# A change to a kernel

A Trainium2 kernel in raw Bass. Each change is traced through the code before it is run; then its result is given, and at the end why.

## The inputs

From the reference program:

~~~python
D_MODEL = 1024
BATCH = 1
SEQ = 1024
DEPTH = 1
GLA_HEADS = 4
GLA_DK = 64
GLA_DV = 128
GLA_RANK = 16
GLA_TAU = 16.0
GLA_CHUNK = 16
DIFF_HEADS = 4
DIFF_DH = 64
DIFF_DV = 2 * DIFF_DH
Q_BLOCK = 128
ALIBI_MAX_BIAS = 8.0
D_FF = 2816
EPS = 1e-6
N_BRANCH = 2
N_MOD = 9
GLA_KW = GLA_HEADS * GLA_DK
GLA_VW = GLA_HEADS * GLA_DV
DIFF_QW = DIFF_HEADS * 2 * DIFF_DH
DIFF_VW = DIFF_HEADS * DIFF_DV
IN_SIZES = (GLA_KW, GLA_KW, GLA_VW, GLA_VW, GLA_RANK, DIFF_QW, DIFF_QW, DIFF_VW, N_BRANCH * D_MODEL)
IN_COLS = GLA_KW * 2 + GLA_VW * 2 + GLA_RANK + DIFF_QW * 2 + DIFF_VW + N_BRANCH * D_MODEL
kernel_name = "hybrid_gla_diffattn_macaron_adaln"
_drawn_inputs = setup_inputs
def setup_inputs(seed: int = 0) -> dict:
    key = jax.random.key(seed)
    ks = jax.random.split(key, 24)
    L, D = DEPTH, D_MODEL
    nrm = jax.random.normal
    def gain(k, n):
        return 1.0 + 0.02 * nrm(k, (L, n), jnp.float32)
    return {
        "x": nrm(ks[0], (BATCH, SEQ, D), jnp.float32),
        "c": nrm(ks[1], (BATCH, D), jnp.float32),
        "w_ada": nrm(ks[2], (L, D, N_MOD * D), jnp.float32) * (0.5 * D ** -0.5),
        "b_ada": 0.02 * nrm(ks[3], (L, N_MOD * D), jnp.float32),
        "ffn1_norm": gain(ks[4], D),
        "ffn1_w_in": nrm(ks[5], (L, D, 2 * D_FF), jnp.float32) * D ** -0.5,
        "ffn1_w_out": nrm(ks[6], (L, D_FF, D), jnp.float32) * D_FF ** -0.5,
        "mix_norm": gain(ks[7], D),
        "w_in": nrm(ks[8], (L, D, IN_COLS), jnp.float32) * D ** -0.5,
        "gla_alpha_w2": nrm(ks[9], (L, GLA_RANK, GLA_KW), jnp.float32) * GLA_RANK ** -0.5,
        "gla_alpha_b": 0.1 * nrm(ks[10], (L, GLA_KW), jnp.float32),
        "gla_head_norm": gain(ks[11], GLA_DV),
        "diff_lq1": 0.1 * nrm(ks[12], (L, DIFF_DH), jnp.float32),
        "diff_lk1": 0.1 * nrm(ks[13], (L, DIFF_DH), jnp.float32),
        "diff_lq2": 0.1 * nrm(ks[14], (L, DIFF_DH), jnp.float32),
        "diff_lk2": 0.1 * nrm(ks[15], (L, DIFF_DH), jnp.float32),
        "diff_head_norm": gain(ks[16], DIFF_DV),
        "w_branch_a": nrm(ks[17], (L, GLA_VW, D), jnp.float32) * GLA_VW ** -0.5,
        "w_branch_b": nrm(ks[18], (L, DIFF_VW, D), jnp.float32) * DIFF_VW ** -0.5,
        "w_out": nrm(ks[19], (L, D, D), jnp.float32) * D ** -0.5,
        "ffn2_norm": gain(ks[20], D),
        "ffn2_w_in": nrm(ks[21], (L, D, 2 * D_FF), jnp.float32) * D ** -0.5,
        "ffn2_w_out": nrm(ks[22], (L, D_FF, D), jnp.float32) * D_FF ** -0.5,
        "final_norm": 1.0 + 0.02 * nrm(ks[23], (D,), jnp.float32),
    }
def setup_inputs(seed=0):
    import zlib
    import numpy as np
    out = dict(_drawn_inputs(seed))
    spreads = {}
    factors = {'b_ada': 2.951,
     'ffn1_norm': 8.0,
     'mix_norm': 8.0,
     'gla_alpha_b': 8.0,
     'gla_head_norm': 23.342,
     'diff_lq1': 7.387,
     'diff_lk1': 3.125,
     'diff_lq2': 64.0,
     'diff_lk2': 6.233,
     'diff_head_norm': 64.0,
     'ffn2_norm': 30.442,
     'final_norm': 8.42}
    for name, (base, spread) in spreads.items():
        noise = np.random.default_rng([zlib.crc32(name.encode()), seed]).standard_normal(out[name].shape)
        drawn = base * np.exp(spread * noise) if base else spread * noise
        out[name] = __import__('jax').numpy.asarray(drawn.astype(out[name].dtype))
    for name, factor in factors.items():
        out[name] = (out[name] * factor).astype(out[name].dtype)
    return out
~~~

## The kernel

This version passes the check below. Parts that the changes do not touch are left out, as marked.

~~~python
import numpy as np
import concourse.bass as bass
from concourse import mybir
from contextlib import ExitStack
import itertools
F32 = mybir.dt.float32
F32R = mybir.dt.float32r
I32 = mybir.dt.int32
ALU = mybir.AluOpType
ACT = mybir.ActivationFunctionType
AX = mybir.AxisListType
P = 128
D = 1024
S = 1024
KT = D // P
TT = S // P
HALF = S // 2
# ... lines 18 to 23 left out
N_MOD = 9
SLOTS = 3
HS_SLOTS = 2 * SLOTS
TILE_HS = 7 * (FT - CLASSIC)
DOWN_STEPS = 7 * PAIRS
FFN_HS = 8 + TILE_HS + DOWN_STEPS
GLA_H, GLA_DK, GLA_DV, GLA_RANK, GLA_TAU = 4, 64, 128, 16, 16.0
DIFF_H, DIFF_DH, DIFF_DV, ALIBI = 4, 64, 128, 8.0
# ... lines 32 to 41 left out
EC = (LEVELS + 2) * P
U_GA, U_GQ, U_GK, U_GV = 0, 1, 3, 5
U_HEAD, U_BRANCH = 9, 25
U_OUT = U_BRANCH + 12
# ... lines 46 to 59 left out
H_B00, H_B10, H_T2, H_T1, H_T3, H_B11, H_T4 = range(7)
# ... lines 61 to 66 stand in the diff
                     ("final_norm", KT), ("c", KT), ("gla_head_norm", 1), ("diff_head_norm", 1)):
# ... lines 68 to 70 left out
def build_program(nc, a, out):
    ctx = ExitStack()
    with ctx:
        def sb(name, shape, dt=F32):
            return ctx.enter_context(nc.sbuf_tensor(name, shape, dt))
        def sem(name):
            return ctx.enter_context(nc.semaphore(name))
        ident = sb("ident", [P, P])
        ones = sb("ones", [P, P])
        vec = sb("vec", [P, P])
        vecT = sb("vecT", [P, P])
        mod = sb("mod", [P, N_MOD * KT])
        scale_c = sb("scale_c", [P, 3, KT])
        gate_c = sb("gate_c", [P, 2, KT])
        dsh = sb("dsh", [P, 2, 4])
        c_act = sb("c_act", [P, KT])
        eps_c = sb("eps_c", [P, 1])
        lams = sb("lams", [P, 6])
# ... lines 89 to 94 left out
        x_rs = sb("x_rs", [P, TT])
# ... lines 96 to 100 left out
        w_hi = sb("w_hi", [P, SLOTS, D], F32R)
        w_lo = sb("w_lo", [P, SLOTS, D], F32R)
        def stage():
            return ExitStack()
        def at(st_, name, shape, dt=F32):
            return st_.enter_context(nc.sbuf_tensor(name, shape, dt))
        FRONT = 18 * 1024
        with stage() as st_:
# ... lines 109 to 119 stand in the diff
            root_diag = at(st_, "root_diag", [P, TT, P])
            sq_out = at(st_, "sq_out", [P, D])
        with stage() as st_:
            at(st_, "pad_un", [P, (FRONT + 32 * 1024) // 4])
            unf = at(st_, "unf", [P, 4, 4, HALF])
# ... lines 125 to 180 left out
        rstd = [ffn_rstd, mix_rstd, ffn_rstd, ffn_rstd]
# ... lines 182 to 187 left out
        def un_place(n, hf, k):
            return (unm if n == 1 else unf)[:, hf + 2 * (k // 4), k % 4, :]
        def block_of(hf, kappa):
            if hf == 0:
                return b_low[:, kappa, 0], b_low[:, kappa, 1]
            both = t4 if kappa == 0 else b11
            return both[:, 0], both[:, 1]
        def u_place(n, hf, k):
            if n == 1:
                return u_hi[:, hf, k, :], u_lo[:, hf, k, :]
            hi, lo = block_of(hf, k // 4)
            return hi[:, k % 4, :], lo[:, k % 4, :]
# ... lines 200 to 252 left out
        ps = [ctx.enter_context(nc.psum_tensor(f"ps{i}", [P, HALF], F32)) for i in range(8)]
        def fm(name):
            return vecT[:, ROWS[name][0]:ROWS[name][1]]
# ... lines 256 to 258 left out
        vecT_ready = sem("vecT_ready")
        c_ready = sem("c_ready")
        x_in = [sem(f"x_in{j}") for j in range(TT // 2)]
        x_t = sem("x_t")
        h_act = sem("h_act")
        ada_in = [sem(f"ada_in{j}") for j in range(KT)]
        ada_used = sem("ada_used")
        quarter_in, QUARTER_BASE = ada_in[:7], (32, 32, 32, 32, 32, 32, 32)
        quarter_rest = [sem(f"quarter_rest{j}") for j in range(2)]
        block_done, BLOCK_BASE = vec_t, 1
        h_dve = sem("h_dve")
# ... lines 270 to 282 stand in the diff
        hs_ready = sem("hs_ready")
        hs_used = sem("hs_used")
        combined = sem("combined")
        classic_done = sem("classic_done")
# ... lines 287 to 293 left out
        ada_sum = sem("ada_sum")
        mod_ready = sem("mod_ready")
        scale_ready = sem("scale_ready")
# ... lines 297 to 305 left out
        rstd_ready = sem("rstd_ready")
        un_ready = sem("un_ready")
        uhi_ready = sem("uhi_ready")
        un2_ready = sem("un2_ready")
        ulo_dve = sem("ulo_dve")
        ulo_pool = sem("ulo_pool")
# ... lines 312 to 381 left out
        lam_s = sem("lam_s")
        lam_ps = sem("lam_ps")
        lam_e = sem("lam_e")
# ... lines 385 to 397 left out
        gate_kept = sem("gate_kept")
# ... lines 399 to 405 stand in the diff
        o_dve = sem("o_dve")
        diag_ready = sem("diag_ready")
        o_stored = sem("o_stored")
        block = ctx.enter_context(nc.Block())
# ... lines 410 to 459 left out
        X_BANK = (0, 1, 4, 5)
        GAIN_BANK = (5, 6, 7, 4)
        Z_BANK = (2, 3, 6, 7)
        def x_copied(engine, i):
            if i < TT and i % 2:
# ... lines 465 to 473 stand in the diff
                   [(hf, k) for hf in range(2) for k in range(LATE, KT)], by_product]
# ... lines 475 to 482 left out
        def add_count(n, hf, k):
            return (n - 1) * 2 * (KT - 1) + added(n).index((hf, k)) + 1
        def ms_bank(n, hf):
            if n == 1:
# ... lines 487 to 497 stand in the diff
            return min(HALF, (i + 1) * P - cc * HALF)
        def half(hf):
            return slice(hf * HALF, (hf + 1) * HALF)
        def tile(t):
            return slice(t * P, (t + 1) * P)
# ... lines 503 to 509 left out
        def k_products(eng, t, c, levels):
            for l in levels:
# ... lines 512 to 521 stand in the diff
            return ada_acc
        def tile_hs(f, t):
            return f * FFN_HS + 8 + 7 * (t - CLASSIC)
# ... lines 525 to 561 left out
        def weight_sum(engine, f, n, odd):
# ... lines 563 to 576 left out
            elif which == Q_S1:
                engine.tensor_tensor(q2, q2, q3, ALU.add).then_inc(done, 1)
            else:
                engine.wait_ge(done, sum_count(f, Q_S2, k))
# ... lines 581 to 587 stand in the diff
            j = n % 4
# ... lines 589 to 661 left out
        def narrow(w, part=0):
# ... lines 663 to 677 left out
        def _(sp):
# ... lines 679 to 692 left out
            def gate_col(f, slot, t, freed):
                ffn_columns(f, slot, bass.ds(t * P, P), freed)
            def up_col(f, slot, t, freed):
                ffn_columns(f, slot, bass.ds(D_FF + t * P, P), freed)
# ... lines 697 to 703 stand in the diff
            def hidden_out(f, t):
# ... lines 705 to 717 left out
            def down(f):
# ... lines 719 to 741 left out
                for i in range(10, DOWN_STEPS):
                    hidden_in(f, i)
                    if i == 12:
# ... lines 745 to 754 stand in the diff
                    sp.wait_ge(half_used, i - 1)
                k, c = q // 2, q % 2
                sp.dma_start(ada_half[:, c, :], a["w_ada"][0][k * P:(k + 1) * P, bass.ds(m * D + c * HALF, HALF)]
# ... lines 758 to 766 stand in the diff
# ... lines 767 to 785 left out
            for t in range(TT):
                sp.dma_start(x_tile[t], a["x"][0][t * P:(t + 1) * P, :]).then_inc(x_in[t // 2], 16)
                if t == 3:
                    for name, (r0, r1) in ROWS.items():
                        src = a[name] if name in ("final_norm",) else a[name][0]
# ... lines 791 to 799 stand in the diff
                columns(u, w, slice(c, c + P))
# ... lines 801 to 891 left out
        def _(pool):
# ... lines 893 to 948 left out
            def classic_low(f, c):
                pool.wait_ge(hs_high, 8 * f + 2 * c + 2)
                slot_low(c % SLOTS).then_inc(hs_ready, 2)
# ... lines 952 to 955 left out
            def adds(n, first=0, last=2 * KT):
                for hf, k in SQUARES[n][first:last]:
# ... lines 958 to 963 left out
                    nc.gpsimd.tensor_tensor(rstd[n][hf], rstd[n][hf], sq_b[n][c % 2], ALU.add).then_inc(sq_used, 1)
            def lows(n, hf, ks):
                for k in ks:
# ... lines 967 to 983 stand in the diff
                                            ALU.subtract).then_inc(w_split, 1)
                    lows(n, 0, (1,))
                    unit_low(1)
                    lows(n, 0, (3, 5))
                    split_unit(U_GQ + 1)
                    lows(n, 0, (7,))
                    pool.wait_ge(mod_ready, N_MOD - 1)
                    pool.wait_ge(x_ready, DOWN_STEPS)
                    nc.gpsimd.memset(low, 1.0).then_inc(low_init, 1)
                else:
                    adds(n, 0, 14)
                    classic_low(1, 0)
                    lows(n, 0, (1,))
# ... lines 997 to 1005 stand in the diff
                nc.gpsimd.tensor_tensor(lo, t_raw_place(q, what, i), hi.bitcast(F32), ALU.subtract).then_inc(tlo_pool, 1)
            def token_sums(q):
                pool.wait_ge(uhi_ready, piece(q, 1, KT - 1) + 1)
                pool.wait_ge(un2_ready, piece(q, 1, KT - 1) // 2 + 1)
# ... lines 1010 to 1090 left out
            def gates():
                token_sums(1)
                t_low(1, "T2", 3)
                t_low(1, "T1", 3)
# ... lines 1095 to 1106 stand in the diff
            split_unit(U_GK)
# ... lines 1108 to 1130 left out
        def _(act):
# ... lines 1132 to 1156 left out
            def unit_high(u):
# ... lines 1158 to 1161 left out
                else:
                    nc.scalar.activation(w_hi[:, u, :], w_raw[:, u, :], ACT.Copy).then_inc(w_high, 1)
            def keep_low(hf):
                act.wait_ge(low_init, 1)
                act.wait_ge(ga_done, hf + 1)
# ... lines 1167 to 1173 stand in the diff
                        unit_high(1)
                    if n == 1 and (hf, k) == (0, 7):
                        squares(n, 12, 16)
                    if n == 1 and (hf, k) == (1, 0):
                        root(n, 1)
                    if n == 1 and (hf, k) == (1, 6):
                        keep_low(0)
                    if n == 2 and (hf, k) == (0, 2):
                        classic_high(1, 1)
                    if n == 2 and (hf, k) == (0, 4):
                        squares(n, 14, 15)
                    if n == 2 and (hf, k) == (0, 6):
                        squares(n, 15, 16)
                    if n == 2 and (hf, k) == (1, 0):
                        classic_high(1, 2)
                        root(n, 1)
                    j = piece(n, hf, k)
                    sh = mod[:, 3 * n * KT + k:3 * n * KT + k + 1]
                    act.wait_ge(un_ready, j + 1)
                    un = un_place(n, hf, k)
                    nc.scalar.activation(u_place(n, hf, k)[0], un, ACT.Identity, bias=sh).then_inc(uhi_ready, 1)
                    if k % 2:
                        act.wait_ge(uhi_ready, j + 1)
                        nc.scalar.activation(un, un, ACT.Identity, bias=sh).then_inc(un2_ready, 1)
# ... lines 1198 to 1254 left out
            def classic_high(f, c):
                act.wait_ge(w_in_sem[c % SLOTS], 16 * raw_loads(f, c))
                if f == 1 and c < SLOTS:
                    act.wait_ge(unit_done, MIX_UNITS - SLOTS + c + 1)
                if f + c > 0:
                    act.wait_ge(hs_high, 8 * f + 2 * c)
                nc.scalar.activation(w_hi[:, c % SLOTS, :], w_raw[:, c % SLOTS, :], ACT.Copy).then_inc(hs_high, 2)
            def classic(f):
                def t_highs(what):
# ... lines 1264 to 1270 stand in the diff
                    classic_high(f, 3)
                else:
                    classic_silu(f, 0, 0)
                    act.wait_ge(hs_used, f * FFN_HS + 2)
# ... lines 1275 to 1593 left out
            def x_square(t):
                act.wait_ge(x_in[t // 2], 32)
                if t > 0:
# ... lines 1597 to 1607 stand in the diff
                act.wait_ge(sq_ready, 8 * hf + 8)
                nc.scalar.activation(x_rs[:, tokens], x_ss[:, tokens], ACT.Ln, bias=eps_c[:, 0:1],
# ... lines 1610 to 1628 stand in the diff
                x_copy(2 * t)
                if t == 2:
                    act.wait_ge(vecT_ready, 1)
                    nc.scalar.activation(c_act[:], fm("c"), ACT.Silu).then_inc(c_ready, 1)
                    nc.scalar.preload_act_table_set("natural_log_exp_and_others")
                if t >= 4:
                    x_copy(2 * t + 1)
                if t % 4 == 3:
# ... lines 1637 to 1649 stand in the diff
            nc.scalar.preload_act_table_set("natural_log_exp_and_others")
            first_root(2, 0, 14)
            classic_high(1, 0)
            norm(2)
            ffn(1)
            for i in range(8):
                kg, t = i // 4, i % 4
# ... lines 1657 to 1665 left out
            for j in range(4):
                act.wait_ge(y_t, 8 + j + 1)
                nc.scalar.activation(o_tile[4 + j][:, half(0)], ps[j][:], ACT.Copy,
                                     scale=rs_col[:, j:j + 1]).then_inc(o_ready, 1)
            act.wait_ge(o_ready, 12)
# ... lines 1671 to 1692 stand in the diff
                    nc.vector.tensor_scalar(acc, ada_half[:, c, :], c_act[:, 0:1], None,
                                            ALU.mult).then_inc(half_used, 1)
                else:
                    dve.wait_ge(half_used, i - 1)
                    nc.vector.scalar_tensor_tensor(acc, ada_half[:, c, :], c_act[:, k:k + 1],
                                                   acc, ALU.mult, ALU.add).then_inc(half_used, 1)
            def chunk_out(m):
                dve.wait_ge(ada_sum, m + 1)
                nc.vector.tensor_tensor(mod[:, bass.ds(m * KT, KT)], sum_cols(m), vecT[:, bass.ds(m * KT, KT)],
                                        ALU.add).then_inc(mod_ready, 1)
            def scale(n, g):
                m = 3 * n + 1
                dve.wait_ge(mod_ready, m + 1)
                nc.vector.scalar_tensor_tensor(scale_c[:, n, :], mod[:, m * KT:(m + 1) * KT], 1.0, fm(g),
                                               ALU.add, ALU.mult).then_inc(scale_ready, 1)
            def out_residual(m, hf):
# ... lines 1709 to 1712 left out
                nc.vector.scalar_tensor_tensor(h[:, m, half(hf)], ps[2 * ((m + 1) % 4) + hf][:],
# ... lines 1714 to 1733 stand in the diff
                    if n == 2 and i in (5, 7):
                        adds(2, 12 + i // 7, 13 + i // 7)
                    if i < 2 * KT:
# ... lines 1737 to 1759 stand in the diff
                low_of(1, 2)
                un_of(1, 5)
                un_of(1, 6)
# ... lines 1763 to 1785 left out
            def token_sums(q):
                sh = 3 * q * KT + 4
                nc.vector.tensor_tensor(dsh[:, q // 2, :], mod[:, sh:sh + 4], mod[:, sh - 4:sh], ALU.subtract).then_inc(dsh_ready, 1)
                dve.wait_ge(dsh_ready, q + 1)
                dve.wait_ge(uhi_ready, piece(q, 1, KT - 1) + 1)
                dve.wait_ge(un_ready, piece(q, 1, KT - 1) + 1)
# ... lines 1792 to 1798 stand in the diff
# ... lines 1799 to 1939 left out
            def ffn(f):
# ... lines 1941 to 1944 left out
# ... lines 1945 to 1951 stand in the diff
                nc.vector.tensor_tensor(out_, x, hi.bitcast(F32), ALU.subtract).then_inc(done, 1)
            def low_scaled(out_, x, scale, hi, done):
                nc.vector.scalar_tensor_tensor(out_, x, scale, hi.bitcast(F32), ALU.mult, ALU.subtract).then_inc(done, 1)
# ... lines 1955 to 1972 left out
            def mixer():
# ... lines 1974 to 2209 left out
                for br in range(2):
                    for m in range(KT):
# ... lines 2212 to 2219 left out
                        for hf in range(2):
# ... lines 2221 to 2232 left out
                            else:
                                nc.vector.tensor_tensor(sig_b[hf], sig, product, ALU.mult).then_inc(gz_ready, 1)
                                dve.wait_ge(gz_ready, 2 * m + hf + 1)
                                nc.vector.tensor_tensor(z[m][:, half(hf)], z[m][:, half(hf)], sig_b[hf],
                                                        ALU.add).then_inc(zz_ready, 1)
                low_z((6, 7))
                dve.wait_ge(h_back, 16)
                for m, hf in [(m, hf) for m in range(LATE) for hf in range(2)] + [(m, 0) for m in range(LATE, KT)]:
# ... lines 2241 to 2247 stand in the diff
            x_copy(1)
            x_copy(3)
# ... lines 2250 to 2259 left out
            for j in range(2):
                nc.vector.tensor_tensor_reduce(out=lamj[:], in0=lamv[0:1, 2 * j, :], in1=lamv[0:1, 2 * j + 1, :],
                                               scale=1.0, scalar=0.0, op0=ALU.mult, op1=ALU.add,
# ... lines 2263 to 2278 stand in the diff
            norm(2)
# ... lines 2280 to 2291 left out
        def _(pe):
            def three(out_, w, x, start, stop):
                for q, (i, j) in enumerate(((0, 0), (0, 1), (1, 0))):
                    mm = nc.tensor.matmul(out_, w[i], x[j], start=(start and q == 0), stop=(stop and q == 2))
                return mm
            def mean_square(n, hf):
                pe.wait_ge(sq_used, half_added(n, hf))
                nc.tensor.matmul(ms_bank(n, hf)[:], ones[:], rstd[n][hf], start=True, stop=True).then_inc(ms_done, 1)
# ... lines 2300 to 2303 left out
            def first_units():
                for hf, k in by_half:
# ... lines 2306 to 2324 left out
                            second_query(0, k_)
# ... lines 2326 to 2339 stand in the diff
                for k in range(KT):
                    if first is not None:
                        pe.wait_ge(made, first + 2 * k + 2)
                    c = slice(k * P, (k + 1) * P)
                    for w, u in ((w_hi, u_hi), (w_hi, u_lo), (w_lo, u_hi)):
                        for hf in range(2):
                            mm = nc.tensor.matmul(ps[bank + hf][:], w[:, slot, c], u[:, hf, k, :],
                                                  start=(k == 0 and u is u_hi and w is w_hi),
                                                  stop=(k == KT - 1 and w is w_lo))
                    if after is not None and k < KT - 1:
# ... lines 2350 to 2378 stand in the diff
                hi, lo = block
                for k in range(4):
                    c = slice(ring % 2 * HALF + k * P, ring % 2 * HALF + (k + 1) * P)
# ... lines 2382 to 2496 left out
            def down(f):
                for n in range(DOWN_STEPS):
# ... lines 2499 to 2517 left out
                    mm.then_inc(hs_used, 1)
# ... lines 2519 to 2524 stand in the diff
                    fast_tile(f, t)
                down(f)
            def mixer():
# ... lines 2528 to 2823 left out
                for hf in range(2):
                    for m in range(LATE, KT):
                        slot = (U_OUT + m) % SLOTS
# ... lines 2827 to 2829 left out
                        for k in range(KT):
                            mm = three(ps[2 * ((m + 1) % 4) + hf][:], (w_hi[:, slot, tile(k)], w_lo[:, slot, tile(k)]),
                                       (u_hi[:, hf, k, :], u_lo[:, hf, k, :]), k == 0, k == KT - 1)
                        mm.then_inc(unit_done if hf else out_half, 1)
# ... lines 2834 to 2865 stand in the diff
# ... lines 2866 to 2901 left out
~~~

## The check

Each version is built for the chip and then run in the instruction-level simulator with its race detector on. The run must end, and the outputs must be finite and agree with the reference within bounds. A version can fail by a data race, a semaphore race, a deadlock, NaN or inf, wrong values, a read of memory that it has not written, or a refusal by the build. The simulator fills memory that was never written with NaN and refuses most reads of bytes that still belong to an earlier tile. The race detector takes semaphore waits and drains, with what follows from them, as order. Queue order serves between TensorE's matmuls and transposes, except in the row-tile case below; on another engine it does not order a compute instruction's write after an earlier compute instruction's read, whatever the distance. It also counts as data races, when nothing orders them, two engines on one PSUM bank and 32-partition quadrant, reads included; two matmuls from different row tiles of one tiling mode into one bank and quadrant; and two Pool instructions in which different Q7 cores both read or both write the same 16 partitions, the cores being counted from each operand's start partition. A wait on an engine's compute instruction covers its earlier compute instructions. Most reads of SBUF or PSUM bytes last written under another tensor's name are refused, padding included.

## Change 1, to the kernel above

~~~diff
--- before.py
+++ after.py
@@ -61,6 +61,7 @@
 Q_S3, Q_S2, Q_S1, Q_S4 = range(4)
 Q_PART = 6
 READS = 4 * 7
+H_ACT, H_DVE = 12, 4
 ROWS = {}
 _n = 0
 for _name, _rows in (("b_ada", N_MOD * KT), ("ffn1_norm", KT), ("mix_norm", KT), ("ffn2_norm", KT),
@@ -109,11 +110,14 @@
             at(st_, "pad_pro", [P, FRONT // 4])
             x_tile = [at(st_, f"x_tile{j}", [P, D])[:] for j in range(TT)]
             at(st_, "pad_sq", [P, 32 * 1024 // 4])
-            ada_full = at(st_, "ada_full", [P, 2 * KT, D])
+            ada_late = [at(st_, "ada_late0", [P, KT, HALF])]
+            ada_early = at(st_, "ada_early", [P, 2 * KT, HALF])
+            ada_late.append(at(st_, "ada_late1", [P, KT, HALF]))
         with stage() as st_:
             at(st_, "pad_acc", [P, 10 * 1024 // 4])
             ada_acc01 = [at(st_, f"ada_acc{j}", [P, D])[:] for j in range(2)]
         with stage() as st_:
+            at(st_, "pad_lam", [P, 8 * 1024 // 4])
             lamv = at(st_, "lamv", [1, 4, DIFF_DH])
             lamj = at(st_, "lamj", [1, DIFF_DH])
         with stage() as st_:
@@ -270,13 +274,14 @@
         gate_high, GATE_HIGH = h_dve, 4
         root_ready = sem("root_ready")
         gate_low, GATE_LOW = root_ready, TT
-        gate_used, GATE_USED = x_t, 4 * TT
-        gate_sum, GATE_SUM = h_act, 4 * TT - 4
+        gate_used, GATE_USED = x_t, 2 * TT + 2
+        gate_sum, GATE_SUM = h_act, H_ACT
         gate_p1, GATE_P1 = c_ready, 1
         gate_step, GATE_STEP = vecT_ready, 1
         gate_out, GATE_OUT = vec_in, 16 * len(ROWS)
         half_in = [sem(f"half_in{j}") for j in range(2)]
         half_used = sem("half_used")
+        late_in, LATE_IN = [quarter_rest[0], quarter_rest[1], half_in[0], half_in[1]], 64
         dsh_ready = sem("dsh_ready")
         gate_ready = sem("gate_ready")
         hs_high = sem("hs_high")
@@ -399,7 +404,8 @@
         pa_done = sem("pa_done")
         gz_ready = sem("gz_ready")
         gains_ready = sem("gains_ready")
-        gate_sig, GATE_SIG = gains_ready, 2
+        part_ready, PART_READY = gains_ready, 2
+        gate_sig, GATE_SIG = gains_ready, 4
         gate_in = ((w2_in, 48), (lam_in, 64), (ada_in[7], 32), (lam_ps, 1))
         y_t = sem("y_t")
         o_ready = sem("o_ready")
@@ -465,9 +471,10 @@
                 engine.wait_ge(h_dve, i // 2 + 1)
             else:
                 engine.wait_ge(h_act, i // 2 + 1 if i < TT else i - 3)
-        def x_group(i):
-            return (i // 2, i % 2) if i < 2 * TT else (4 * (i // 8 - 2) + i % 8 // 2, i % 2)
+        def ada_part(m, k, c):
+            return ada_early[:, m * KT + k, :] if c == 0 else ada_late[m][:, k, :]
         by_half = [(hf, k) for hf in range(2) for k in range(KT)]
+        by_quarter = [(hf, 4 * kg + j) for kg in range(2) for hf in range(2) for j in range(4)]
         LATE = KT - SLOTS
         by_product = [(hf, 4 * kg + j) for hf, kg in ((1, 0), (0, 1), (0, 0), (1, 1)) for j in range(4)]
         SQUARES = [by_half, by_product, [(hf, k) for k in range(LATE) for hf in range(2)] +
@@ -487,11 +494,11 @@
                 return ps[(1, 4)[hf]]
             return ps[5] if (n, hf) == (3, 1) else ps[2 + hf]
         def root_place(n, hf):
-            return ms_bank(n, hf)[:] if n in (1, 2) else rstd[n][hf]
+            return ms_bank(n, hf)[:] if n < 3 else rstd[n][hf]
         def half_added(n, hf):
             return max(add_count(n, *x) for x in added(n) if x[0] == hf)
         def piece(n, hf, k):
-            return (2 * n + hf) * KT + k
+            return 8 * (k // 4) + 4 * hf + k % 4 if n == 0 else (2 * n + hf) * KT + k
         def out_res(m, hf):
             return 2 * m + hf + 1 if m < LATE else 2 * LATE + hf * SLOTS + m - LATE + 1
         def width(i, cc):
@@ -512,10 +519,10 @@
                 e = first_halves(ed[c][:, l * P:(l + 1) * P], l)
                 mult = eng.tensor_tensor(e, e, first_halves(gk[c][:, tile(t)], l), ALU.mult)
             return mult
-        def sum_cols(m):
-            if m == 1:
-                return ps[6][:, KT:2 * KT]
-            return ps[7 if m in (0, 3, 5, 7) else 3][:, 0:KT]
+        def sum_cols(m, part=0):
+            if m < 2:
+                return (ps[7][:, 0:KT], ps[6][:, KT:2 * KT])[m] if part == 0 else ps[1][:, m * KT:(m + 1) * KT]
+            return ps[7 if m in (3, 5, 7) else 3][:, 0:KT]
         def acc_of(m):
             if isinstance(m, int) and m < 2:
                 return ada_acc01[m]
@@ -581,7 +588,7 @@
                 engine.tensor_tensor(q1, q1, s2_place(k), ALU.subtract).then_inc(done, 1)
         def quarter_loaded(f, name, k):
             if name in ("Q01", "Q11") and k >= Q_PART:
-                return quarter_rest[("Q01", "Q11").index(name)], 16 * (f + 1)
+                return quarter_rest[("Q01", "Q11").index(name)], LATE_IN + 16 * (f + 1)
             j = {"Q00": 6 if k < 2 else 0 if k < 8 else (1 if k < 10 else 2), "Q10": 3, "Q01": 4, "Q11": 5}[name]
             return quarter_in[j], QUARTER_BASE[j] + 16 * (f + 1)
         def x_loaded(f, n):
@@ -697,7 +704,7 @@
             def columns_in(f, r):
                 c = r - SLOTS
                 if c < 4:
-                    freed = f * FFN_HS + 2 * max(c, 1 - f) + 2 if c >= 0 else None
+                    freed = f * FFN_HS + 2 * max(c, 2 - 2 * f) + 2 if c >= 0 else None
                 else:
                     freed = tile_hs(f, c // 2) + 6 + c % 2
                 (up_col if r % 2 else gate_col)(f, r % SLOTS, r // 2, freed)
@@ -745,10 +752,9 @@
                         quarter_load(f, quarter_in[5], q11[:, 0:Q_PART, :], 1, 1, 0, Q_PART)
                     if i == 15:
                         quarter_load(f, quarter_rest[1], q11[:, Q_PART:PAIRS, :], 1, 1, Q_PART, PAIRS)
-            def ada_whole(m, k):
-                slot = m * KT + k
-                sp.dma_start(ada_full[:, slot, :], a["w_ada"][0][k * P:(k + 1) * P, m * D:(m + 1) * D]
-                             ).then_inc(ada_in[k // 2 if m == 0 else KT // 2 + k // 2], 16)
+            def ada_first(m, k, c):
+                sp.dma_start(ada_part(m, k, c), a["w_ada"][0][k * P:(k + 1) * P, m * D + c * HALF:m * D + (c + 1) * HALF]
+                             ).then_inc(late_in[k // 2] if c else ada_in[k], 16)
             def ada_piece(m, q):
                 i = 2 * KT * (m - 2) + q
                 if not (isinstance(i, int) and i < 2):
@@ -758,9 +764,15 @@
                              ).then_inc(half_in[c], 16)
             def ffn(f):
                 if f == 0:
+                    for k in range(KT):
+                        for m in range(2):
+                            ada_first(m, k, 0)
                     gate_col(f, 0, 0, None)
                     up_col(f, 1, 0, None)
                     gate_col(f, 2, 1, None)
+                    for k in range(KT):
+                        for m in range(2):
+                            ada_first(m, k, 1)
                 else:
                     for r, load in enumerate((gate_col, up_col, gate_col)):
                         sp.wait_ge(w_split, MIX_UNITS - SLOTS + r + 1)
@@ -791,9 +803,6 @@
                         sp.dma_start(vec[r0:r1, :], src.rearrange("(r c) -> r c", c=P)).then_inc(vec_in, 16)
             for j, name in enumerate(("diff_lq1", "diff_lk1", "diff_lq2", "diff_lk2")):
                 sp.dma_start(lamv[0:1, j, :], a[name]).then_inc(lam_in, 16)
-            for m in range(2):
-                for k in range(KT):
-                    ada_whole(m, k)
             ffn(0)
             W = a["w_in"][0]
             def mix_columns(u, w, c):
@@ -967,17 +976,19 @@
                     j = piece(n, hf, k)
                     hi, lo = u_place(n, hf, k)
                     pool.wait_ge(un2_ready, j // 2 + 1)
-                    if n == 0:
-                        pool.wait_ge(uhi_ready, j + 1)
                     nc.gpsimd.tensor_tensor(lo, un_place(n, hf, k), hi.bitcast(F32), ALU.subtract).then_inc(ulo_pool, 1)
             def norm(n):
                 if n == 0:
                     first_low(0, 0)
                     first_low(1, 0)
+                    lows(n, 0, (1, 3))
+                    lows(n, 1, (1,))
+                    classic_low(0, 2)
+                    lows(n, 1, (3,))
                     first_low(0, 1)
-                    lows(n, 0, (1,))
                     first_low(1, 1)
-                    lows(n, 0, (3, 5, 7))
+                    lows(n, 0, (5, 7))
+                    lows(n, 1, (5, 7))
                 elif n == 1:
                     pool.wait_ge(w_high, U_GA + 1)
                     nc.gpsimd.tensor_tensor(narrow(ga_w, 1), narrow(w_raw), narrow(ga_w).bitcast(F32),
@@ -997,9 +1008,8 @@
                     classic_low(1, 1)
                     lows(n, 0, (3, 5, 7))
                     classic_low(1, 2)
-                lows(n, 1, (1, 3, 5, 7))
-                if n == 0:
-                    classic_low(0, 2)
+                if n > 0:
+                    lows(n, 1, (1, 3, 5, 7))
             def t_low(q, what, i):
                 hi, lo = t_place(q, what, i)
                 pool.wait_ge(thi_ready, thi_index(q, what, i))
@@ -1095,12 +1105,6 @@
                 pool.wait_ge(spill, 16)
                 for t in range(GATE_TILES):
                     gate_tile(t)
-            pool.wait_ge(lam_s, 2)
-            for t in range(TT):
-                if t % 4 == 0:
-                    pool.wait_ge(rstd_ready, t // 4 + 1)
-                nc.gpsimd.tensor_scalar(root_diag[:, t, :], ident[:], x_rs[:, t:t + 1], None,
-                                        ALU.mult).then_inc(root_ready, 1)
             norm(0)
             ffn(0)
             norm(1)
@@ -1167,7 +1171,7 @@
                 nc.scalar.activation(low[0:2 * GLA_RANK, half(hf)], ps[hf][0:2 * GLA_RANK, :],
                                      ACT.Copy).then_inc(low_ready, 1)
             def norm(n, first=0, last=2 * KT):
-                for hf, k in by_half[first:last]:
+                for hf, k in (by_half if n else by_quarter)[first:last]:
                     if n == 1 and (hf, k) == (0, 2):
                         unit_high(0)
                     if n == 1 and (hf, k) == (0, 4):
@@ -1264,7 +1268,6 @@
                     for i in range(4):
                         t_high(2 * f, what, i)
                 if f == 0:
-                    classic_high(f, 2)
                     classic_silu(f, 0, 0)
                     classic_silu(f, 0, 1)
                     act.wait_ge(hs_used, f * FFN_HS + 2)
@@ -1597,11 +1600,9 @@
                     act.wait_ge(sq_ready, 2 * t)
                 nc.scalar.activation(sq_out[:], x_tile[t], ACT.Square, accum_out=x_ss[:, t:t + 1]).then_inc(sq_ready, 2)
             def x_copy(i):
-                t, kg = x_group(i)
-                tokens = slice(t % 4 * P, (t % 4 + 1) * P)
-                out_ = h[:, 4 * kg:4 * kg + 4, tile(t)] if i < 2 * TT else unf[:, t // 4 + 2 * kg, :, tokens]
+                t, kg = i // 2, i % 2
                 act.wait_ge(x_t, i + 1)
-                nc.scalar.activation(out_, ps[X_BANK[i % 4]][:].rearrange("p (k s) -> p k s", k=4),
+                nc.scalar.activation(h[:, 4 * kg:4 * kg + 4, tile(t)], ps[X_BANK[i % 4]][:].rearrange("p (k s) -> p k s", k=4),
                                      ACT.Copy).then_inc(h_act, 1)
             def x_root(hf):
                 tokens = slice(4 * hf, 4 * hf + 4)
@@ -1610,19 +1611,10 @@
                                      scale=1.0 / D).then_inc(ln_ready, 1)
                 act.wait_ge(ln_ready, hf + 1)
                 nc.scalar.activation(x_rs[:, tokens], x_rs[:, tokens], ACT.Exp, scale=-0.5).then_inc(rstd_ready, 1)
-            def first_norm():
-                act.wait_ge(scale_ready, 1)
-                act.wait_ge(h_act, 4 * TT - 4)
-                for hf, k in by_half:
-                    j = piece(0, hf, k)
-                    un = un_place(0, hf, k)
-                    if k % 2:
-                        nc.scalar.activation(un, un, ACT.Identity, bias=mod[:, k:k + 1],
-                                             scale=scale_c[:, 0, k:k + 1]).then_inc(un2_ready, 1)
-                        act.wait_ge(un2_ready, j // 2 + 1)
-                    else:
-                        act.wait_ge(un_ready, j + 2)
-                    nc.scalar.activation(u_place(0, hf, k)[0], un, ACT.Copy).then_inc(uhi_ready, 1)
+                act.wait_ge(rstd_ready, hf + 1)
+                for t in range(4 * hf, 4 * hf + 4):
+                    nc.scalar.activation(root_diag[:, t, :], ident[:], ACT.Copy,
+                                         scale=x_rs[:, t:t + 1]).then_inc(root_ready, 1)
             act.wait_ge(const_ready, 4)
             for t in range(TT):
                 x_square(t)
@@ -1637,13 +1629,9 @@
                     x_root(t // 4)
             act.wait_ge(lam_ps, 1)
             nc.scalar.activation(lams[:, 2:4], ps[6][:, 0:2], ACT.Exp).then_inc(lam_e, 1)
-            for i in range(2 * TT, 4 * TT - 2):
-                x_copy(i)
-            classic_high(0, 0)
-            for i in range(4 * TT - 2, 4 * TT):
-                x_copy(i)
-            classic_high(0, 1)
-            first_norm()
+            for c in range(3):
+                classic_high(0, c)
+            norm(0)
             ffn(0)
             norm(1, 2)
             mixer()
@@ -1671,22 +1659,39 @@
             act.dma_start(out[0][(TT - 1) * P:S, half(0)], o_tile[TT - 1][:, half(0)]).then_inc(o_stored, 16)
         @block.vector
         def _(dve):
-            def chunk(m):
-                acc = acc_of(m)
+            def first_chunks(c):
                 for k in range(KT):
-                    piece_ = ada_full[:, KT * m + k, :]
-                    dve.wait_ge(ada_in[m * KT // 2 + k // 2], 32)
-                    if k == 0:
-                        nc.vector.tensor_scalar(acc, piece_, c_act[:, 0:1], None, ALU.mult).then_inc(ada_used, 1)
-                    else:
-                        dve.wait_ge(ada_used, KT * m + k)
-                        nc.vector.scalar_tensor_tensor(acc, piece_, c_act[:, k:k + 1], acc,
-                                                       ALU.mult, ALU.add).then_inc(ada_used, 1)
+                    if c == 0:
+                        dve.wait_ge(ada_in[k], 32)
+                    elif k % 2 == 0:
+                        dve.wait_ge(late_in[k // 2], LATE_IN)
+                    for m in range(2):
+                        acc = ada_acc01[m][:, half(c)]
+                        if k == 0:
+                            nc.vector.tensor_scalar(acc, ada_part(m, k, c), c_act[:, 0:1], None, ALU.mult).then_inc(ada_used, 1)
+                        else:
+                            dve.wait_ge(ada_used, 2 * KT * c + 2 * k + m - 1)
+                            nc.vector.scalar_tensor_tensor(acc, ada_part(m, k, c), c_act[:, k:k + 1], acc,
+                                                           ALU.mult, ALU.add).then_inc(ada_used, 1)
+            def first_mods(c):
+                four = slice(4 * c, 4 * c + 4)
+                dve.wait_ge(ada_sum, c + 1)
+                for m in range(2):
+                    nc.vector.tensor_tensor(mod[:, m * KT + 4 * c:m * KT + 4 * c + 4], sum_cols(m, c)[:, four],
+                                            vecT[:, m * KT + 4 * c:m * KT + 4 * c + 4],
+                                            ALU.add).then_inc(mod_ready if c else part_ready, 1)
+                if c:
+                    dve.wait_ge(mod_ready, 2)
+                else:
+                    dve.wait_ge(part_ready, PART_READY + 2)
+                nc.vector.scalar_tensor_tensor(scale_c[:, 0, four], mod[:, KT + 4 * c:KT + 4 * c + 4], 1.0,
+                                               fm("ffn1_norm")[:, four], ALU.add, ALU.mult).then_inc(scale_ready, 1)
+                dve.wait_ge(scale_ready, c + 1)
             def ada_piece(m, q):
                 i = 2 * KT * (m - 2) + q
                 k, c = q // 2, q % 2
                 acc = ada_acc[:, c * HALF:(c + 1) * HALF]
-                dve.wait_ge(half_in[c], 16 * (KT * (m - 2) + k + 1))
+                dve.wait_ge(half_in[c], LATE_IN + 16 * (KT * (m - 2) + k + 1))
                 if q < 2:
                     if not (isinstance(m, int) and m == 2):
                         dve.wait_ge(ada_sum, m)
@@ -1714,20 +1719,24 @@
                                                mod[:, 5 * KT + m:5 * KT + m + 1], h[:, m, half(hf)],
                                                ALU.mult, ALU.add).then_inc(res_ready, 1)
             def un_of(n, i):
-                hf, k = by_half[i]
+                hf, k = (by_half if n else by_quarter)[i]
                 j = piece(n, hf, k)
                 if k == 0:
-                    dve.wait_ge(rstd_ready, 2 * n + hf + 1)
+                    if n == 0:
+                        dve.wait_ge(x_t, 2 * TT + hf + 1)
+                        dve.wait_ge(h_act, H_ACT)
+                    else:
+                        dve.wait_ge(rstd_ready, 2 * n + hf + 1)
                 nc.vector.scalar_tensor_tensor(un_place(n, hf, k), root_place(n, hf), scale_c[:, n, k:k + 1],
                                                h[:, k, half(hf)], ALU.mult, ALU.mult).then_inc(un_ready, 1)
             def low_of(n, i):
-                hf, k = by_half[i]
+                hf, k = (by_half if n else by_quarter)[i]
                 dve.wait_ge(uhi_ready, piece(n, hf, k) + 1)
                 hi, lo = u_place(n, hf, k)
                 nc.vector.scalar_tensor_tensor(lo, un_place(n, hf, k), mod[:, 3 * n * KT + k:3 * n * KT + k + 1],
                                                hi.bitcast(F32), ALU.add, ALU.subtract).then_inc(ulo_dve, 1)
             def norm(n, first=0):
-                dve.wait_ge(scale_ready, n + 1)
+                dve.wait_ge(scale_ready, n + 2)
                 for i in range(first, 2 * KT + 1):
                     if n == 2 and i in (3, 6):
                         out_residual(KT - 2 if i == 3 else KT - 1, 1)
@@ -1737,23 +1746,12 @@
                         un_of(n, i)
                     if i % 2:
                         low_of(n, i - 1)
-            def first_norm():
-                dve.wait_ge(scale_ready, 1)
-                dve.wait_ge(h_act, 20)
-                for i in range(0, 2 * KT + 2, 2):
-                    if i == KT:
-                        dve.wait_ge(h_act, 28)
-                    if i < 2 * KT:
-                        hf, k = by_half[i]
-                        un = un_place(0, hf, k)
-                        nc.vector.tensor_scalar(un, un, scale_c[:, 0, k:k + 1], mod[:, k:k + 1], ALU.mult,
-                                                ALU.add).then_inc(un_ready, 2)
-                    if i > 0:
-                        hf, k = by_half[i - 2]
-                        hi, lo = u_place(0, hf, k)
-                        dve.wait_ge(uhi_ready, piece(0, hf, k) + 1)
-                        nc.vector.tensor_tensor(lo, un_place(0, hf, k), hi.bitcast(F32),
-                                                ALU.subtract).then_inc(ulo_dve, 1)
+            def first_norm(c):
+                for i in range(8 * c, 8 * c + 9):
+                    if i < 8 * c + 8:
+                        un_of(0, i)
+                    if i % 2:
+                        low_of(0, i - 1)
             def second_norm():
                 low_of(1, 0)
                 un_of(1, 4)
@@ -1792,7 +1790,7 @@
                 for i in range(3):
                     u00, u01, u10, u11 = [(unm if q == 1 else unf)[:, j, i] for j in range(4)]
                     shift = mod[:, sh + i:sh + i + 1]
-                    if i == 1 or q == 0:
+                    if i == 1:
                         if i == 1:
                             dve.wait_ge(un2_ready, piece(q, 1, 5) // 2 + 1)
                             dve.wait_ge(ulo_pool, piece(q, 1, 5) // 2 + 1)
@@ -1945,7 +1943,7 @@
                 if f == 0:
                     scale(1, "mix_norm")
                     scale(2, "ffn2_norm")
-                    dve.wait_ge(scale_ready, 3)
+                    dve.wait_ge(scale_ready, 4)
                 dve.wait_ge(gate_ready, f + 1)
                 down(f)
             def low_part(out_, x, hi, done):
@@ -2241,7 +2239,7 @@
                     out_residual(m, hf)
                 out_residual(LATE, 1)
             def x_copy(i):
-                t, kg = x_group(i)
+                t, kg = i // 2, i % 2
                 dve.wait_ge(x_t, i + 1)
                 nc.vector.tensor_copy(h[:, 4 * kg:4 * kg + 4, tile(t)],
                                       ps[X_BANK[i % 4]][:].rearrange("p (k s) -> p k s", k=4)).then_inc(h_dve, 1)
@@ -2263,16 +2261,16 @@
                                                accum_out=lams[0:1, j:j + 1]).then_inc(lam_s, 1)
                 dve.wait_ge(lam_s, j + 1)
             dve.wait_ge(c_ready, 1)
-            chunk(0)
+            first_chunks(0)
+            first_mods(0)
+            first_norm(0)
+            first_chunks(1)
+            first_mods(1)
+            first_norm(1)
             dve.wait_ge(lam_e, 1)
             nc.vector.tensor_tensor(lams[:, 4:5], lams[:, 3:4], lams[:, 2:3], ALU.subtract).then_inc(lam_ready, 1)
             dve.wait_ge(lam_ready, 1)
             nc.vector.tensor_scalar(lams[:, 5:6], lams[:, 4:5], -LAM_INIT, None, ALU.add).then_inc(lam_ready, 1)
-            chunk(1)
-            chunk_out(0)
-            chunk_out(1)
-            scale(0, "ffn1_norm")
-            first_norm()
             ffn(0)
             second_norm()
             mixer()
@@ -2326,14 +2324,17 @@
                     if hf == 1:
                         mm = second_query(1, k)
                 mm.then_inc(unit_done, 1)
+            def first_sums(c):
+                pe.wait_ge(ada_used, 2 * KT * (c + 1))
+                for m in range(2):
+                    for j in range(4 * c, 4 * c + 4):
+                        mm = nc.tensor.matmul(sum_cols(m, c)[:, j:j + 1], ada_acc01[m][:, tile(j)], ones[:, 0:1],
+                                              start=True, stop=True)
+                mm.then_inc(ada_sum, 1)
             def column_sums(m):
-                if isinstance(m, int) and m < 2:
-                    pe.wait_ge(ada_used, KT * (m + 1))
-                else:
-                    pe.wait_ge(half_used, 2 * KT * (m - 1))
-                acc = acc_of(m)
+                pe.wait_ge(half_used, 2 * KT * (m - 1))
                 for j in range(KT):
-                    mm = nc.tensor.matmul(sum_cols(m)[:, j:j + 1], acc[:, tile(j)], ones[:, 0:1], start=True, stop=True)
+                    mm = nc.tensor.matmul(sum_cols(m)[:, j:j + 1], ada_acc[:, tile(j)], ones[:, 0:1], start=True, stop=True)
                 mm.then_inc(ada_sum, 1)
             def project(n, slot, bank, first=None, made=None, after=None):
                 pe.wait_ge(w_split, n + 1)
@@ -2350,29 +2351,45 @@
                         for t in ((0, 1) if k == 0 else (k + 1,)):
                             after(t)
                 return mm
+            def classic_step(f, t, hf, i, k):
+                unit = 2 * t + i
+                if t == 0 or (f == 0 and i == 0 and k < 4):
+                    j = piece(2 * f, hf, k)
+                    pe.wait_ge(ulo_pool if k % 2 else ulo_dve, j // 2 + 1)
+                hi, lo = block_of(hf, k // 4)
+                mm = three(ps[4 - 4 * t + 2 * i + hf][:],
+                           (w_hi[:, unit % SLOTS, tile(k)], w_lo[:, unit % SLOTS, tile(k)]),
+                           (hi[:, k % 4, :], lo[:, k % 4, :]), k == 0, k == KT - 1)
+                if k == KT - 1:
+                    if hf == (1, 0)[t]:
+                        mm.then_inc(hs_used, 2)
+                    else:
+                        mm.then_inc(classic_done, 1)
+            def first_quarters():
+                pe.wait_ge(hs_ready, 2)
+                for hf in range(2):
+                    for k in range(4):
+                        for i in range(2):
+                            classic_step(0, 0, hf, i, k)
+                pe.wait_ge(hs_ready, 4)
+                for hf in range(2):
+                    if hf == 1:
+                        first_sums(1)
+                        pe.wait_ge(mod_ready, 2)
+                    for k in range(4):
+                        classic_step(0, 1, hf, 0, k)
             def classic(f, t):
-                n = 2 * f
                 for hf in ((0, 1), (1, 0))[t]:
                     order = [(k, i) for i in range(2) for k in range(KT)]
-                    if (t, hf) == (0, 0) or (f, t) == (1, 0):
+                    if (t, hf) == (0, 0) or (f, t) in ((1, 0), (0, 0)):
                         order = [(k, i) for k in range(KT) for i in range(2)]
                     for k, i in order:
-                        unit = 2 * t + i
-                        pe.wait_ge(hs_ready, (2 if k < 4 else 4) if (f, t) == (0, 0) else f * FFN_HS + 2 * unit + 2)
-                        if t == 0:
-                            j = piece(n, hf, k)
-                            pe.wait_ge(ulo_pool if k % 2 else ulo_dve, j // 2 + 1)
-                        hi, lo = block_of(hf, k // 4)
-                        mm = three(ps[4 - 4 * t + 2 * i + hf][:],
-                                   (w_hi[:, unit % SLOTS, tile(k)], w_lo[:, unit % SLOTS, tile(k)]),
-                                   (hi[:, k % 4, :], lo[:, k % 4, :]), k == 0, k == KT - 1)
-                        if k == KT - 1:
-                            if hf == (1, 0)[t]:
-                                mm.then_inc(hs_used, 2)
-                            else:
-                                mm.then_inc(classic_done, 1)
-                        if (t, hf, i, k) == (0, 0, 0, 4) and n == 2:
-                            mean_square(n, 1)
+                        if f == 0 and k < 4 and (t, i) != (1, 1):
+                            continue
+                        pe.wait_ge(hs_ready, 6 if (f, t) == (0, 0) else f * FFN_HS + 2 * (2 * t + i) + 2)
+                        classic_step(f, t, hf, i, k)
+                        if (t, hf, i, k) == (0, 0, 0, 4) and f == 1:
+                            mean_square(2, 1)
             def product(n, block, bank, first):
                 pe.wait_ge(hs_ready, n + 1)
                 ring = ring_of(n)
@@ -2519,6 +2536,8 @@
                     if n == MS_AT:
                         mean_square(2 * f + 1, 0)
             def ffn(f):
+                if f == 0:
+                    first_quarters()
                 classic(f, 0)
                 classic(f, 1)
                 for t in range(CLASSIC, FT):
@@ -2834,32 +2853,30 @@
                         if (hf, m) == (1, LATE):
                             mean_square(2, 0)
             pe.wait_ge(const_ready, 4)
-            for i in range(4 * TT):
-                t, kg = x_group(i)
+            for i in range(2 * TT):
+                t, kg = i // 2, i % 2
                 if i == 5:
                     pe.wait_ge(vec_in, 16 * len(ROWS))
                     nc.tensor.transpose(ps[7][:, 0:N_ROWS], vec[0:N_ROWS, :], ident[0:N_ROWS, 0:N_ROWS]).then_inc(vec_t, 1)
-                if i == 2 * TT:
-                    pe.wait_ge(lam_s, 2)
-                    nc.tensor.matmul(ps[6][:, 0:2], ones[0:1, :], lams[0:1, 0:2], start=True, stop=True).then_inc(lam_ps, 1)
-                if i < 2 * TT and kg == 0:
+                if kg == 0:
                     pe.wait_ge(x_in[t // 2], 32)
-                if i >= 2 * TT and kg == 0:
-                    pe.wait_ge(root_ready, t + 1)
                 if i >= 4:
                     x_copied(pe, i - 4)
                 for k in range(4):
-                    out_, block = ps[X_BANK[i % 4]][:, tile(k)], x_tile[t][:, tile(4 * kg + k)]
-                    if i < 2 * TT:
-                        mm = nc.tensor.transpose(out_, block, ident[:])
-                    else:
-                        mm = nc.tensor.matmul(out_, block, root_diag[:, t, :], start=True, stop=True)
+                    mm = nc.tensor.transpose(ps[X_BANK[i % 4]][:, tile(k)], x_tile[t][:, tile(4 * kg + k)], ident[:])
                 mm.then_inc(x_t, 1)
-                if i == 3 * TT - 1:
-                    column_sums(0)
-                if i == 4 * TT - 1:
-                    column_sums(1)
-            pe.wait_ge(h_act, 4 * TT - 4)
+            pe.wait_ge(lam_s, 2)
+            nc.tensor.matmul(ps[6][:, 0:2], ones[0:1, :], lams[0:1, 0:2], start=True, stop=True).then_inc(lam_ps, 1)
+            for hf in range(2):
+                pe.wait_ge(root_ready, 4 * hf + 4)
+                for t in range(4 * hf, 4 * hf + 4):
+                    mm = nc.tensor.matmul(ps[2 + hf][:, tile(t % 4)], ones[:], root_diag[:, t, :], start=True, stop=True)
+                mm.then_inc(x_t, 1)
+            pe.wait_ge(vecT_ready, 1)
+            pe.wait_ge(lam_e, 1)
+            first_sums(0)
+            pe.wait_ge(h_act, H_ACT)
+            pe.wait_ge(h_dve, H_DVE)
             ffn(0)
             mixer()
             ffn(1)
~~~

### Trace

1. Hunks in order:
- `H_ACT, H_DVE = 12, 4`.
- `ada_full` becomes `ada_late0`, `ada_early`, `ada_late1`; `lamv` moves up 8 KiB.
- `gate_used`, `gate_sum`, `late_in`, and `part_ready`/`gate_sig` on `gains_ready` get new bases.
- `x_group` goes; `ada_part` and `by_quarter` come; `root_place`, `piece` and `sum_cols` change for n = 0.
- `quarter_loaded` adds 64; `columns_in` changes `freed`; `ada_first` replaces `ada_whole` in SP.
- Pool: `norm(0)` reordered, the `root_diag` loop removed.
- ACT: `norm(0)` by quarters, `classic_high(0, 2)` earlier, `root_diag` made here, second x copies removed.
- DVE: `first_chunks`, `first_mods`, `first_norm(c)`; `scale_ready` counts one more; `token_sums` branch changed.
- PE: `first_sums`, `classic_step`, `first_quarters`, `ones` times `root_diag` into `ps[2]`, `ps[3]`.

2. Space. Old `ada_full` is 16 x 4096 = 65536 bytes. New is 16384 + 32768 + 16384 = 65536. In the front, `root_diag` is 0 to 4 KiB, `sq_out` 4 to 8, `lamv` from 8 KiB for 1 KiB plus `lamj` 256 bytes, `ada_acc01` 10 to 18, `x_tile` from 18. Nothing there overlaps, so `lamv` no longer has to be dead before `root_diag`, which answers the loss of the Pool `lam_s` wait.

3. Copy counts. ACT does `x_copy(2 * t)` for t = 0..7 and `x_copy(2 * t + 1)` for t = 4..7: 12. DVE does 1, 3, 5, 7: 4. `x_copied(pe, i - 4)` at i = 15 asks for copy 11: `h_act` 8, reachable. `x_t` is 16 from the copies plus 2: 18 = `2 * TT + 2`. `root_ready` ends at 8 = TT. These agree with the bases.

4. Does DVE read its own `h` writes without a semaphore? Copies 1, 3, 5, 7 write k = 4..7 of tokens 0..511. `un_of` waits `x_t` at 17; PE passed `h_dve` 4 at i = 11 (through `x_copied(7)`) before that increment. Order holds by waits. `dve.wait_ge(h_act, H_ACT)` covers the ACT part.

5. Root broadcast. `out = ones.T @ root_diag[:, t]` gives x_rs of each token on all partitions. ACT waits `rstd_ready` hf + 1, then writes four diagonals; PE waits `root_ready` 4 and 8. Four start=True products fill disjoint columns of one bank and never accumulate, so cleared bits do no harm. `un_of` reads one PSUM and one SBUF tensor, within the limit of one PSUM input that the Trainium skill's PSUM page gives for VectorE.

6. Chunk counts. c = 0: k = 0 gives `ada_used` 1, 2; k = 1, m = 0 waits 1, m = 1 waits 2; k = 7, m = 1 waits 14 and gives 16. c = 1: k = 1, m = 0 waits 17, the k = 0 product of m = 0. `first_sums` waits 16 and 32. Each `ada_in[k]` gets two DMAs = 32; each `late_in` gets 2 k x 2 m = 4 DMAs = 64. All waits are for full counts.

7. Mods. `first_mods(0)` adds 2 to `part_ready`, base 2, and waits 4. The first two increments of `gains_ready` are in left-out lines; the old `gate_sig` base was also 2. `first_mods(1)` brings `mod_ready` to 2, the old total. `scale_ready`: 2, then scales 1 and 2: 4, matching `wait_ge(scale_ready, 4)` and `n + 2` for n = 2.

8. Piece order. `by_quarter` gives (0,0..3), (1,0..3), (0,4..7), (1,4..7); `piece` gives 0..15 in that order. Pool's odd pieces run (0,1), (0,3), (1,1), (1,3), (0,5), (0,7), (1,5), (1,7): j = 1, 3, ..., 15, so `ulo_pool` is j // 2 + 1 throughout. DVE lows at i = 1, 3, 5, 7 serve j = 0, 2, 4, 6, then 8..14. The dropped Pool `uhi_ready` wait is covered: ACT posts `uhi_ready` before the matching `un2_ready`.

9. Split counts. Pool's order is the two first parts, `classic_low(0, 2)`, then the two second parts. With one increment per part, as the old 2-then-4 waits show, `hs_ready` runs 1, 2, 4, 5, 6. PE waits 2 for units 0 and 1 at k below 4, 4 for unit 2, 6 for k = 4..7, 8 for unit 3. All match.

10. `freed` becomes 6 for c = 0, 1, 2 at f = 0. Could that be a wait on `hs_used`? Then unit 3's load would wait for a count PE reaches only after unit 3's hf = 1 product. The `ffn_columns` body is left out. The old `max(c, 1 - f)` fits raw slots released by their low split: units 0 and 1 were both fully split at `hs_ready` 4, and now at 6. Under `hs_used`, unit 0 would have been done at 2 with no reason for the maximum. The numbers fit `hs_ready`, so no cycle is shown.

11. PE banks in `first_quarters`. Tile 0 uses 4, 6, 5, 7. Banks 6 and 7 held sums; DVE read them before `ulo_dve` 1. The earlier users of 6 and 7 are closed by `lam_e` and `vecT_ready`. Unit 2 uses `ps[0]`; `first_sums(1)` uses `ps[1]` columns 4..7 and 12..15, and `pe.wait_ge(mod_ready, 2)` precedes unit 2's hf = 1 in that bank. Both banks were released by the `h_act` and `h_dve` waits. Unit 3 uses 2 and 3, where DVE reads the roots; PE passed `ulo_dve` 8 first, which follows every `un_of`.

12. Every (t, hf, i) bank sees k = 0..7 once: t = 0 has k below 4 in the quarters and the rest in `classic`; unit 2 likewise; unit 3 is whole because `(t, i) != (1, 1)` exempts it. Banks differ per group, so no start clears another's bits. `hs_used` goes 2, 4, 6, 8 as before.

13. Cycle search. DVE's first norm half needs only ACT. ACT needs three weight slots, loaded after the early ada pieces. PE's `first_sums(1)` needs `ada_used` 32, after `first_norm(0)`, which needs no PE result from the quarters. No cycle.

14. `token_sums(0)`: even pieces no longer carry the shift in `un`, since ACT rewrites only odd k. i = 0 and 2 take the branch with shift and `dsh`; i = 1 takes the other. `dsh` is computed for q = 0. Consistent.

15. Overlay. The first half writes `b_low[:, 0]` and `t4`, two 16 KiB pairs, while `first_chunks(1)` still needs the two late tensors. Placements are in left-out lines. The 16 + 32 + 16 KiB split suits `t4` over `ada_early`. Second-half blocks are written after `un_ready` 9, which follows all late reads.

16. Shared `half_in`. `ada_piece` for i < 2 issues with no wait of its own. If it ran while DVE still waited for 64, its 16 could fill that count. `hs_ready` 6 does not imply DVE passed those waits; `hs_ready` 8 does, since Pool reaches unit 3 after its last lows. The call site is left out, so this stays open. `quarter_rest` loads come in `down`, after all of it.

17. Forecast: all printed counts, banks and orders agree. The riskiest new access is the reuse of `ps[1]` for late sums inside open groups, closed by `pe.wait_ge(mod_ready, 2)`. The remaining risk is the first ada pieces on `half_in` and the unseen overlay. A pass is expected.

Verdict before the run: it passes the check (chance of passing: 75 in 100).

### Result

The version passed the check. It also gave the right result on a Trainium2 chip.

## Why change 1 passed

A near version failed with a data race:

~~~text
PsumBankConflict: PSUM bank conflict (core 0): PE WRITE(ps6) and the earlier Activation READ(ps6) both use PSUM bank 6, partitions 0-31, and nothing orders them: the earlier instruction is Activation instruction #34 and engine PE is only synchronized with Activation instructions through #33.
Prior Instruction I-3394 : ACT Activation wait:S[lam_ps]>=1 out=[dt.float32@lams_set+2:[[6, 128], [1, 2]]] in=[dt.float32@ps6_set:[[512, 128], [1, 2]], 0, 1, 0] func=ActivationFunctionType.Exp  update:S[lam_e]++1
[cut]
~~~

From that version to this one:

~~~diff
--- before.py
+++ after.py
@@ -2874,4 +2874,5 @@
                 mm.then_inc(x_t, 1)
             pe.wait_ge(vecT_ready, 1)
+            pe.wait_ge(lam_e, 1)
             first_sums(0)
             pe.wait_ge(h_act, H_ACT)
~~~

The tightest place is bank 6. `nc.tensor.matmul(ps[6][:, 0:2], ...)` puts the lambda sums there and ACT reads them with `nc.scalar.activation(lams[:, 2:4], ps[6][:, 0:2], ACT.Exp)`. Now `first_sums(0)` follows soon after, and `sum_cols(1, 0)` is `ps[6][:, KT:2 * KT]`. The columns are disjoint, but the check counts two engines on one bank and quadrant as a race. The Trainium skill's PSUM page gives the same bank and quadrant rule for the chip.

The near version lacked only `pe.wait_ge(lam_e, 1)`. Its message names PE's write of `ps6` against ACT instruction #34, the Exp that waits on `lam_ps` and increments `lam_e`. PE was synchronized with ACT only through #33, likely the last `root_diag` write, which PE takes through `root_ready` 8. The Exp comes after that on ACT, and `vecT_ready` says nothing about it. The added wait is met only when the Exp has finished.

Before the change, the Exp preceded ACT's second set of copies. `column_sums(1)` ran at i = 31, after `x_copied(pe, 27)` had waited for `h_act` 24, past the 12 copies before the Exp. Removing those copies removed that cover.

The trace in hindsight. The forecast was right. Step 11 decided it: it closes the earlier users of banks 6 and 7 by `lam_e` and `vecT_ready`, although the last step names `ps[1]` as the riskiest access. A step is false. Step 13: "DVE's first norm half needs only ACT"; DVE also waits on PE, through `dve.wait_ge(ada_sum, c + 1)` and `dve.wait_ge(x_t, 2 * TT + hf + 1)`. Both increments come before `first_quarters`, so its finding of no cycle stands. Steps 9, 10, 15 and 16 rested on left-out lines: the increments of `first_low`, the body of `ffn_columns`, the overlay and the call site of the first ada pieces. The pass settles these doubts for this version as far as the check sees, the sharing of `half_in` included.

To carry over. When a change removes work whose waits also ordered another engine's PSUM read, look for that read's own completion wait before the next write to the same bank and quadrant, even at disjoint columns.
